# A change to a kernel

A Trainium2 kernel in raw Bass. Each change is traced through the code before it is run; then its result is given, and at the end why.

## The inputs

From the reference program:

~~~python
D_MODEL = 1024
BATCH = 1
SEQ = 512
DEPTH = 1
NSA_HEADS = 8
NSA_KV_GROUPS = 2
NSA_HEAD_DIM = 64
CMP_LEN = 32
CMP_STRIDE = 16
CMP_HIDDEN = 256
SEL_BLOCK = 64
SEL_TOPK = 16
WINDOW = 512
MLA_HEADS = 8
MLA_NOPE = 64
MLA_ROPE = 32
MLA_V = 64
MLA_Q_RANK = 384
MLA_KV_RANK = 256
ROPE_THETA = 10000.0
D_FF = 4 * D_MODEL
Q_BLOCK = 128
EPS = 1e-6
FORCE_BONUS = 1000.0
NSA_HG = NSA_HEADS // NSA_KV_GROUPS
NSA_Q_DIM = NSA_HEADS * NSA_HEAD_DIM
NSA_KV_DIM = NSA_KV_GROUPS * NSA_HEAD_DIM
IN_SPLITS = (NSA_Q_DIM, NSA_KV_DIM, NSA_KV_DIM, NSA_KV_DIM, NSA_KV_DIM, NSA_KV_DIM, NSA_KV_DIM,
             3 * NSA_HEADS, MLA_Q_RANK, MLA_KV_RANK, MLA_ROPE, D_MODEL, D_MODEL)
IN_DIM = sum(IN_SPLITS)
CHUNK = 64
HEAD_SIZE = 64
D_RWKV = D_MODEL
N_RWKV_HEADS = D_RWKV // HEAD_SIZE
D_CONV = D_MODEL
CONV_WIDTH = 31
D_DECAY_LORA = 64
D_AAA_LORA = 64
D_GATE_LORA = 128
D_FF_2 = 4 * D_MODEL
N_BRANCHES = 2
RMS_EPS = 1e-6
LN_EPS = 1e-5
GN_EPS = 64e-5
DECAY_OFFSET = 0.5
def setup_inputs(seed=0):
    out = dict(first_inputs(seed))
    for name, value in second_inputs(seed + 1).items():
        if name != "x":
            out[name + "_2"] = value
    return out
def setup_inputs(seed=0):
    import zlib
    import numpy as np
    out = dict(_drawn_inputs(seed))
    spreads = {}
    factors = {'b_ada': 2.791,
     'g_mix': 4.188,
     'pe_ck': 8.0,
     'pe_cv': 5.324,
     'g_cq': 8.0,
     'g_ckv': 7.805,
     'b_gate_2': 3.369,
     'aaa_a0_2': 3.689,
     'k_k_2': 28.258,
     'ln_x_g_2': 3.965,
     'ln_x_b_2': 8.0,
     'conv_b_2': 4.483,
     'conv_ln_g_2': 3.225,
     'conv_ln_b_2': 8.0,
     'norm_ff_g_2': 3.212}
    for name, (base, spread) in spreads.items():
        noise = np.random.default_rng([zlib.crc32(name.encode()), seed]).standard_normal(out[name].shape)
        drawn = base * np.exp(spread * noise) if base else spread * noise
        out[name] = __import__('jax').numpy.asarray(drawn.astype(out[name].dtype))
    for name, factor in factors.items():
        out[name] = (out[name] * factor).astype(out[name].dtype)
    return out
~~~

## The kernel

This version passes the check below. Parts that the changes do not touch are left out, as marked.

~~~python
from contextlib import ExitStack
import numpy as np
import concourse.bass as bass
from concourse import mybir
F32 = mybir.dt.float32
F32R = mybir.dt.float32r
ACT = mybir.ActivationFunctionType
ALU = mybir.AluOpType
AXIS = mybir.AxisListType.X
P = 128
S = 512
D = 1024
KT = D // P
TT = S // P
DFF = 4 * D
NCH = DFF // D
H, G, DH = 8, 2, 64
HG = H // G
CL, CS, CHID = 32, 16, 256
NC = S // CS - CL // CS + 1
LP = CL * DH // P
MH, NOPE, ROPE, MV = 8, 64, 32, 64
DQK = NOPE + ROPE
QR, KVR = 384, 256
EPS = 1e-6
BIG = 1e30
SLOPES = [2.0 ** (-8.0 * h / H) for h in range(1, H + 1)]
RH, RN = 16, 64
CH = 64
NCK = S // CH
LEVELS = 5
CONV = 31
LORA = 64
LN_EPS, GN_EPS = 1e-5, 64e-5
DECAY = float(np.exp(np.float32(-0.5)))
NBANK = 7
OBANK = 7
NRAW, NHL = 4, 2
RAW_FIRST, RAW_CK = 7, 6
EARLY = 3
def vec_columns():
    names = [("c", 8), ("b_ada", 48), ("g_mix", 8), ("g_cq", 3), ("g_ckv", 2), ("g_mlp", 8), ("g_final", 8),
             ("pe_ck", LP), ("pe_cv", LP), ("w_ck2", 256), ("w_cv2", 128), ("norm_mix_g_2", 8), ("b_gate_2", 16), ("mu_rkv_2", 24),
             ("mu_lora_2", 24), ("decay_w0_2", 8), ("aaa_a0_2", 8), ("k_k_2", 8), ("k_a_2", 8), ("r_k_2", 8), ("ln_x_g_2", 8),
             ("ln_x_b_2", 8), ("conv_w_2", CONV * 8), ("conv_b_2", 8), ("conv_ln_g_2", 8), ("conv_ln_b_2", 8),
             ("norm_ff_g_2", 8), ("norm_final_g_2", 8)]
    at, n = {}, 0
    for name, w in names:
        at[name] = n
        n += w
    return at, n
VEC, NVEC = vec_columns()
AHEAD = [("z", 11), ("z", 4), ("z", 12), ("z", 5), ("z", 13), ("z", 14), ("z", 15)]
FRONT = [("z", 10), ("bkv", 0), ("z", 7), ("bkv", 1), ("ck", 0, 0), ("ss", "cq"), ("ck", 0, 1), ("z", 9), ("root", "cq"), ("ck", 0, 2), ("ck", 0, 3),
         ("z", 6), ("norm", "cq"), ("ck", 1, 0), ("ck", 1, 1), ("ck", 1, 2), ("z", 8), ("kc",), ("ck", 1, 3), ("gt",), ("vt", 0), ("vt", 1),
         ("ss", "ckv"), ("z", 0), ("root", "ckv"), ("vc",), ("norm", "ckv")]
INSIDE = [("z", 1), ("z", 2), ("z", 3)]
Q_PARTS = {2 * TT * i + q: (f, 2 * q, 2 * q + 2) for i, f in enumerate(INSIDE) for q in range(4)}
CK_PARTS = LP // 4
Z_LATE = [f for f in FRONT if f[0] == "z"] + INSIDE
def ada_beside(f):
    n = Z_LATE.index(f)
    return [("ada", 2, n)] if n < KT else []
def begun(m):
    return min(m + 2, len(AHEAD))
# ... lines 66 to 85 left out
def mlp_order():
    order = [(1, 0)]
    for c in range(1, NCH):
        order += [(1, c), (2, c - 1)]
    return order + [(2, NCH - 1)]
def mlp_blocks(n):
    out = []
    for half, c in mlp_order():
        for m in range(KT):
            out += [("split", (f"fc{half}", n, c, m))] + ([("raw", ("ada", 5, m))] if (n, half, c) == (1, 1, 0) else [])
    return out
def parts(what, n):
    return [("part", what, KT * i // n, KT * (i + 1) // n) for i in range(n)]
def tile_ahead(j):
    k, r, v, g = (parts(what, 4) for what in (("rkv", j, 1), ("rkv", j, 0), ("rkv", j, 2), ("glu", j, 1)))
    return (k + [("lw2", j)] + r[:2] + [("mix", j, 1), ("scan", j)] + r[2:] + [("la2", j)] + v[:2] + [("mix", j, 0), ("kk", j)]
            + v[2:3] + [("lg2", j)] + v[3:] + [("kkss", j)] + g[:1] + [("mix", j, 2)] + g[1:2] + [("kkb", j)] + g[2:3] + [("bonus", j)]
            + g[3:] + [("at", j)])
def first_tile():
    v, g1, g0 = (parts(what, 1) for what in (("rkv", 0, 2), ("glu", 0, 1), ("glu", 0, 0)))
    k, r = parts(("rkv", 0, 1), KT), parts(("rkv", 0, 0), KT)
    normed = [("norm2", i) for i in range(KT)]
    last0, own0, last1, own1 = (parts(("lora", i, half), 1) for i in range(2) for half in (1, 0))
    return ([("scale", 0, 1)] + k[:-1] + r[:1] + k[-1:] + r[1:4] + [("factor", 1)] + normed[:2] + [("mix", 0, 1)] + normed[2:5] + r[4:]
            + normed[5:] + [("factor", 0), ("mix", 0, 0), ("scale", 0, 0)] + last0 + [("scale", 1, 1)] + own0
            + [("xn", 0), ("scale", 1, 0), ("hidden", 0)] + last1 + [("xput", 0)] + [("lw2", 0), ("la2", 0)] + own1 + [("scan", 0), ("hidden", 1), ("kk", 0)]
            + v + [("lg2", 0), ("kkss", 0), ("mix", 0, 2)] + g1 + [("kkb", 0)] + g0 + [("bonus", 0), ("at", 0), ("re", 0)])
# ... lines 113 to 117 left out
        def slot(taps):
            got = [ahead.pop(0)] if ahead else []
            while ahead and ahead[0][0] != "part":
                got.append(ahead.pop(0))
            return got + [("conv", j, taps)]
# ... lines 123 to 151 left out
GATES_IN = 5
POOL_F = 6
KK_EPS = 1e-12
RKV_SLOT = {1: 0, 0: 1, 2: 0}
IN_BANKS = ("lw2", "la2", "lg2", "kkss", "bonus", "tok", "mb", "mk", "inv", "akv", "ip", "iy", "tav", "rr", "pt", "qq", "st", "gnm", "gnv", "kkb", "gnb")
BLOCKS = weight_blocks()
BLOCK_AT = {what: b for b, (_, what) in enumerate(BLOCKS)}
def raw_slots():
    slot, turn, before = [], [], []
# ... lines 161 to 173 left out
RAW_SLOT, RAW_TURN, RAW_BEFORE = raw_slots()
SPLIT_AT = {}
# ... lines 176 to 178 left out
SPLITS = list(SPLIT_AT)
def place(s):
    return s if s < len(AHEAD) else (s - len(AHEAD)) % NHL
def place_before(s):
    return s - NHL if s >= len(AHEAD) + NHL else s - len(AHEAD)
NSA_UNITS = [(2 * m + i, qt, br) for m in range(H // 2) for qt in range(TT) for br in (1, 2) for i in range(2)]
PAIR_STEPS = 2 * TT
MLA_UNITS = [(2 * m + i, qt, None) for m in range(MH // 2) for qt in range(TT) for i in range(2)]
UNITS = {"nsa": NSA_UNITS, "mla": MLA_UNITS}
TOGETHER = {"nsa": 2, "mla": 2}
LAGS = {"nsa": (3, 4), "mla": (3, 4)}
PROBS = {tag: TOGETHER[tag] * (lag_t + 1) for tag, (lag_t, _) in LAGS.items()}
TURNED = {tag: TOGETHER[tag] * (lag_o - lag_t + 1) for tag, (lag_t, lag_o) in LAGS.items()}
# ... lines 192 to 194 left out
    both = lambda i: list(range(n * i, n * i + n))
# ... lines 196 to 208 left out
def attention_order(tag):
    for kind, us in attention_steps(tag):
        if kind == "Q" or kind[0] == "C":
            yield kind, us
            continue
        for u in us:
            yield kind, u
def attention_banks(tag):
    for kind, u in attention_order(tag):
        if kind == "Q" and u[2] == KT:
            yield u[0]
        elif kind in ("S", "PT"):
            yield kind, tag, u
        elif kind in ("CS", "CT"):
            yield from ((kind, tag, u, i) for i in range(2))
def bank_order():
    out = [("ss", "mix"), ("rb", "mix")] + AHEAD
    for f in FRONT:
        if f[0] == "ck":
            if f[2] == CK_PARTS - 1:
                out += [("ckh", f[1], ht) for ht in range(2)]
        elif f[0] not in ("bkv", "root"):
            out.append(("rb", f[1]) if f[0] == "norm" else f)
    out += list(attention_banks("nsa")) + [("ada", 2)]
    out += [("uq", h) for h in range(MH)] + [("uk", i) for i in range(MH // 2)] + [("uv", t) for t in range(TT)]
    out += list(attention_banks("mla"))
    out += [("gate", m) for m in range(9)] + [("ada", 3)] + [("gate", m) for m in range(9, 16)]
    for m in range(KT):
        out += [("on", m), ("om", m)] + ([("ada", 4)] if m == 0 else [])
    out += [("wo", m) for m in range(KT)]
    out += [("ss", "mlp"), ("rb", "mlp")]
    for half, c in mlp_order():
        for m in range(KT):
            out += [(f"fc{half}", 1, c, m)] + ([("ada", 5)] if (half, c, m) == (1, 1, 0) else [])
    out += [("ss", "final"), ("ss", "mix2")]
    for f in rwkv_order():
        if f[0] == "part" and f[3] == KT:
            if f[1] == ("rkv", 0, 0):
                out += [("rb", "mix2"), ("rb", "final")]
            out.append(f[1])
        elif f[0] in IN_BANKS:
            out.append(f)
    pr = [("pr", m) for m in range(KT)]
    out += [("convmean",)] + pr[:2] + [("ss", "conv"), pr[2], ("rb", "conv")] + pr[3:] + [("pc", m) for m in range(KT)]
    out += [("wo2", m) for m in range(KT)]
    second = [(f"fc{half}", 2, c, m) for half, c in mlp_order() for m in range(KT)]
    out += [("ss", "ff2"), second[0], ("rb", "ff2")] + second[1:]
    return out + [("ss", "final2"), ("rb", "final2")]
BANK_ORDER = bank_order()
FILL = {name: n for n, name in enumerate(BANK_ORDER)}
def bank_places():
    bank, turn, used, at = {}, {}, [0] * NBANK, [0] * 6
# ... lines 261 to 277 left out
        bank[name], turn[name] = b, used[b]
        used[b] += 1
    return bank, turn
BANK, TURN = bank_places()
LAST_BESIDE = [name for name in BANK_ORDER[:FILL["CS", "nsa", 0, 0]] if BANK[name] == NBANK - 1][-1]
def obank(pair):
    return OBANK - pair % 2
BLOCK_LAST = {}
# ... lines 286 to 288 left out
NORMS = [("mix", KT), ("cq", 3), ("ckv", 2), ("mlp", KT), ("final", KT), ("mix2", KT), ("conv", KT), ("ff2", KT),
         ("final2", KT)]
SQ_AT = {}
# ... lines 292 to 296 left out
SUM_OF = {"mix": 0, "mlp": 0, "final": 0, "mix2": 1, "conv": 0, "ff2": 1, "final2": 0}
ADD_AT = {e: n for n, e in enumerate(e for e in SQ_AT if e[0] in SUM_OF and e[1])}
SQ_SLOTS = [e for e in SQ_AT if e[0] not in SUM_OF or e[1]]
SQ_SLOT = {e: n for n, e in enumerate(SQ_SLOTS)}
def split_order():
    out = [("mix", k) for k in range(KT)] + [("cq", k) for k in range(3)] + [("ckv", k) for k in range(2)]
    out += [("y", m) for m in range(KT)] + [("mlp", k) for k in range(KT)]
    out += [("hid", 1, c, m) for c in range(NCH) for m in range(KT)]
    out += [("early2", k) for k in range(KT)] + [("mix2", k) for k in range(KT)] + [("conv", k) for k in range(KT)]
    out += [("y2", m) for m in range(KT)] + [("early", k) for k in range(KT)] + [("ff2", k) for k in range(KT)]
    return out + [("hid", 2, c, m) for c in range(NCH) for m in range(KT)]
SPLIT_EVENTS = split_order()
EVENT = {name: n for n, name in enumerate(SPLIT_EVENTS)}
NTMP = 3
ADA_AT = {what: n for n, what in enumerate(what for _, what in BLOCKS if what[0] == "ada")}
# ... lines 312 to 332 left out
def rwkv_constants():
    i, t = np.arange(P)[:, None], np.arange(P)[None, :]
    same = i // CH == t // CH
    own = lambda m: np.where(i < CH, m[:, :CH], m[:, CH:])
    out = [own(i < t), same & (i <= t), np.broadcast_to(np.arange(S) % CH > 0, (P, S))]
    for lv in range(LEVELS + 1):
        b = 1 << lv
        joins = (i // (2 * b) == t // (2 * b)) & (i // b % 2 == 0) & (t // b % 2 == 1)
        out.append(own(joins if lv == 0 else joins.T))
    out.append(own(i == t))
    out.append(i // RN == t // RN)
    return np.concatenate(out, 1).astype(np.float32)
CONSTS = {"rw": (1 + LEVELS + 1 + 1) * CH + 2 * P + S, "eye_ones": 2 * P + H // 2, "alibi": S, "cmpb": TT * NC, "causal": S, "rope": S}
def build_program(nc, io):
    x_in, vec_in, w_in, out = io["x"], io["vec"], io["w"], io["out"]
    ctx = ExitStack()
    with ctx:
        def sb(name, shape, dt=F32, at=ctx):
            return at.enter_context(nc.sbuf_tensor(name, shape, dt))
        def sem(name):
            return ctx.enter_context(nc.semaphore(name))
# ... lines 354 to 356 left out
        eye, ones = eye_ones[:, 0:P], eye_ones[:, P:2 * P]
# ... lines 358 to 361 left out
        ah = sb("ah", [P, 2, KT, S], F32R)
        tmp = sb("tmp", [P, NTMP, S])
        sq = sb("sq", [P, 2, S])
        sq_sum = sb("sq_sum", [P, 2, S])
        rs = sb("rs", [P, 2 * TT + len(NORMS) + KT])
        mod = sb("mod", [P, 48])
        modg = sb("modg", [P, 2 * KT])
        sb("to_line", [P, 32])
        psum = ctx.enter_context(nc.psum_tensor("psum", [P, 8, S], F32))
# ... lines 371 to 410 left out
        spread_x = [qT[:, i, :] for i in range(4)] + [ksd[:, i, :] for i in range(G)] + [kwd[:, i, :] for i in range(G)]
        mod_sum = [mod_sums[:, i, :] for i in range(2)]
# ... lines 413 to 423 left out
            bkv = sb("bkv", [P, 2, LP, G * NC], F32, at)
# ... lines 425 to 427 left out
        with ExitStack() as at:
            taken = [0]
            def work(name, cols):
                taken[0] += cols
                return sb(name, [P, cols], F32, at)
            def both(name, cols):
                return [work(f"{name}{hh}", cols)[:, :].rearrange("p (t n) -> p t n", t=TT) for hh in range(2)]
            rw = work("rw", CONSTS["rw"])
# ... lines 436 to 476 left out
            coh = sb("coh", [P, 2, KT, S], F32R, at)
            aoh = sb("aoh", [P, 2, KT, S], F32R, at)
            sg2 = sb("sg2", [P, 16, S], F32, at)
        ao_kept = nc.dram_tensor("ao_kept", (KT, P, S), F32, kind="Internal").ap()
        x_kept = nc.dram_tensor("x_kept", (P, KT * S), F32, kind="Internal").ap()
        with ExitStack() as at:
            hidden = [sb(f"hidden{i}", [P, 2, KT, S], F32R, at) for i in range(2)]
        x_loaded = [sem(f"x_loaded{i}") for i in range(KT // 2)]
        vec_loaded, vec_rest_loaded = sem("vec_loaded"), sem("vec_rest_loaded")
        mod_taken, mod_summed, mod_ready, x_scaled = sem("mod_taken"), sem("mod_summed"), sem("mod_ready"), sem("x_scaled")
        const_loaded = {n: sem(f"{n}_loaded") for n in CONSTS}
        w_loaded = [sem(f"w_loaded{i}") for i in range(NRAW + RAW_FIRST + RAW_CK)]
        raw_used = sem("raw_used")
        hi_done, lo_done = sem("hi_done"), sem("lo_done")
        filled = sem("filled")
        emptied = [sem(f"emptied{i}") for i in range(NBANK)]
        dve_step, act_step = sem("dve_step"), sem("act_step")
        sq_ready, sq_used, sq_added = sem("sq_ready"), sem("sq_used"), sem("sq_added")
        root_done, rs_ready = sem("root_done"), sem("rs_ready")
        pre_split, hi_ready, hl_ready = sem("pre_split"), sem("hi_ready"), sem("hl_ready")
# ... lines 497 to 522 left out
        def bank(name):
            return psum[:, BANK[name], :]
        def wait_filled(eng, name):
            eng.wait_ge(filled, FILL[name] + 1)
        def wait_emptied(eng, name):
            eng.wait_ge(emptied[BANK[name]], TURN[name] + 1)
        def emptied_by(ins, name):
            ins.then_inc(emptied[BANK[name]], 1)
        def roots(name):
            return rs[:, TT:2 * TT] if name == "mix2" else rs[:, 0:TT]
        def vcol(name, k=0, n=1):
            return vec[:, VEC[name] + k:VEC[name] + k + n]
        def wait_loaded(eng, what):
            b = BLOCK_AT[what]
            eng.wait_ge(w_loaded[RAW_SLOT[b]], 16 * (RAW_TURN[b] + 1))
        def raw_of(what):
            n = RAW_SLOT[BLOCK_AT[what]]
            if n < NRAW:
                return raw[:, n, :]
            return raw_first[:, n - NRAW, :] if n < NRAW + RAW_FIRST else raw_ck[:, n - NRAW - RAW_FIRST, :]
        def hi_weight(n):
            return whi[:, n, :] if n < NHL else (w_ahead if n < NHL + 3 else w_ahead2)[:, 2 * ((n - NHL) % 3), :]
        def lo_weight(n):
            return wlo[:, n, :] if n < NHL else (w_ahead if n < NHL + 3 else w_ahead2)[:, 2 * ((n - NHL) % 3) + 1, :]
        def spare(i):
            return ftok.rearrange("p t h a n -> p (t h a n)") if i == 0 else tav.rearrange("p t a h n -> p (t a h n)")
        def ada_sum(s):
            return {2: sq_sum, 3: sq, 4: sq, 5: sq_sum}[s][:, 0:2, :].rearrange("p a n -> p (a n)")
        def merge_gate(m):
            return (sg_in if m < GATES_IN else sg2)[:, m, :]
        def state(c):
            return qs[:, 0, :] if c == 1 else st[:, c, :]
        block = ctx.enter_context(nc.Block())
        @block.sync
        def _(sp):
# ... lines 558 to 563 left out
            for b, (kind, what) in enumerate(BLOCKS):
                if what[0] == "ck" and RAW_TURN[b] == 0:
                    wait_filled(sp, AHEAD[-1])
                if RAW_BEFORE[b] is not None:
                    old_kind, old = BLOCKS[RAW_BEFORE[b]]
# ... lines 569 to 572 left out
                    elif old[0] == "mod":
                        sp.wait_ge(mod_taken, KT * old[1] + 4 * old[2] + 4)
                    elif old[0] == "ck" and old[2] < CK_PARTS - 1:
                        sp.wait_ge(raw_used, old[1] * (CK_PARTS - 1) + old[2] + 1)
                    else:
                        wait_filled(sp, ("ckh", old[1], 1))
                sp.dma_start(raw_of(what), w_in[b]).then_inc(w_loaded[RAW_SLOT[b]], 16)
                if what == ("mod", KT - 1, 1):
                    sp.dma_start(vec[:, first:], vec_in[:, first:]).then_inc(vec_rest_loaded, 16)
# ... lines 582 to 588 left out
        @block.gpsimd
        def _(pool):
            low = [0]
            def weights_ahead(n):
                while low[0] <= min(n, len(SPLITS) - 1):
                    s = low[0]
                    pool.wait_ge(hi_done, s + 1)
                    pool.tensor_tensor(lo_weight(place(s)), raw_of(SPLITS[s]), hi_weight(place(s)).bitcast(F32), ALU.subtract).then_inc(lo_done, 1)
                    low[0] += 1
            wait_emptied(pool, ("rb", "mix"))
            for m in range(KT):
                pool.tensor_tensor(spread_x[m], x[:, m, :], sq_sum[:, 1, :], ALU.mult).then_inc(x_scaled, 1)
                weights_ahead(min(m, len(AHEAD) - 1))
            weights_ahead(SPLIT_AT["rkv", 0, 1] - 1)
            weights_ahead(SPLIT_AT["rkv", 0, 1] + 1)
            wait_filled(pool, ("fc2", 1, NCH - 1, KT - 1))
            pool.memset(rkvp[:, :, 0:1], 0.0).then_inc(zeros_done, 1)
            pool.memset(upad[:, 0:CONV - 1], 0.0).then_inc(zeros_done, 1)
            pool.memset(ewall[:, :, 0:1], 1.0).then_inc(zeros_done, 1)
            weights_ahead(SPLIT_AT["rkv", 0, 1])
            for i in range(2):
                pool.memset(spare(i)[:, 0:1], 0.0).then_inc(zeros_done, 1)
            psteps = 0
            for f in rwkv_order():
# ... lines 613 to 616 left out
                elif kind == "norm2":
                    e = EVENT["mix2", j]
                    pool.wait_ge(hi_ready, e + 1)
                    pool.tensor_tensor(ah[:, 1, j, :], tmp[:, e % NTMP, :], ah[:, 0, j, :].bitcast(F32), ALU.subtract).then_inc(hl_ready, 1)
                elif kind == "kk":
                    pool.wait_ge(kmod_ready, j + 1)
# ... lines 623 to 660 left out
        def _(pe):
            fills = [0]
            def begin(name):
                assert FILL[name] == fills[0], (name, BANK_ORDER[fills[0]])
                fills[0] += 1
                free(name)
            def free(name):
                if TURN[name]:
                    pe.wait_ge(emptied[BANK[name]], TURN[name])
            def three(dst, w, wcols, a, k, first, last, a_moving=True):
                wh, wl = hi_weight(w)[:, wcols], lo_weight(w)[:, wcols]
                h_, l_ = a[:, 0, k], a[:, 1, k]
                if a_moving:
                    pe.matmul(dst, wh, h_, start=first, stop=False)
                    pe.matmul(dst, wh, l_, start=False, stop=False)
                    return pe.matmul(dst, wl, h_, start=False, stop=last)
                pe.matmul(dst, h_, wh, start=first, stop=False)
                pe.matmul(dst, l_, wh, start=False, stop=False)
                return pe.matmul(dst, h_, wl, start=False, stop=last)
            def product(name, what, a, kts, col0=0, event=None):
                s = SPLIT_AT[what]
                pe.wait_ge(lo_done, s + 1)
                begin(name)
                for i, k in enumerate(kts):
                    if event is not None:
                        pe.wait_ge(hl_ready, EVENT[event + (i,)] + 1)
                    mm = three(bank(name), place(s), slice(col0 + i * P, col0 + i * P + P), a, k, i == 0, i == len(kts) - 1)
                mm.then_inc(filled, 1)
            def ada(s):
                begin(("ada", s))
                pe.wait_ge(ada_used, KT * (s - 1))
                for n in range(KT):
                    mm = pe.matmul(bank(("ada", s))[:, n:n + 1], ada_sum(s)[:, n * P:n * P + P], ones[:, 0:1], start=True, stop=True)
                mm.then_inc(filled, 1)
            def product_pair(names, a, event, lag=2):
                for name in names:
                    pe.wait_ge(lo_done, SPLIT_AT[name] + 1)
                    begin(name)
                for i in range(KT + lag):
                    if i < KT:
                        pe.wait_ge(hl_ready, EVENT[event + (i,)] + 1)
                    for name, k in zip(names, (i, i - lag)):
                        if 0 <= k < KT:
                            mm = three(bank(name), place(SPLIT_AT[name]), slice(k * P, k * P + P), a, k, k == 0, k == KT - 1)
                            if k == KT - 1:
                                mm.then_inc(filled, 1)
            def sum_squares(name):
                for k in range(dict(NORMS)[name]):
                    sum_step(name, k)
# ... lines 710 to 724 left out
            def sum_total(name):
                begin(("ss", name))
                pe.wait_ge(sq_added, ADD_AT[name, KT - 1] + 1)
                for t in range(TT):
                    mm = pe.matmul(bank(("ss", name))[:, t:t + 1], sq_sum[:, SUM_OF[name], t * P:t * P + P], ones[:, 0:1],
                                   start=True, stop=True)
                mm.then_inc(filled, 1)
            def spread(name):
                begin(("rb", name))
                pe.wait_ge(rs_ready, [n for n, _ in NORMS].index(name) + 1)
                for t in range(TT):
                    mm = pe.matmul(bank(("rb", name))[:, t * P:t * P + P], roots(name)[:, t:t + 1].to_broadcast([P, P]), eye, start=True, stop=True)
                mm.then_inc(filled, 1)
            def attention(tag, units, at):
                base = {"nsa": 0, "mla": len(NSA_UNITS)}[tag]
                probs, turned, scores, values = at
                for kind, us in attention_steps(tag):
# ... lines 742 to 756 left out
                    if kind == "CT":
                        pe.wait_ge(c_ready, us + 1)
                        for i in range(2):
                            begin(("CT", tag, us, i))
                            for qt in range(TT):
                                mm = pe.transpose(bank(("CT", tag, us, i))[0:NC, qt * P:qt * P + P], cp[:, i, qt, :], eye)
                            mm.then_inc(filled, 1)
                        continue
                    if kind == "CO":
# ... lines 766 to 777 left out
                    if kind == "Q":
# ... lines 779 to 785 left out
                        if k1 == KT:
                            assert FILL[what] == fills[0], what
                            fills[0] += 1
                            mm.then_inc(filled, 1)
                        continue
                    h0, qt, br = units[us[0]]
                    if kind == "S":
                        for u in us:
                            begin(("S", tag, u))
                        for u in us:
                            q, k, w = scores(*units[u])
                            pe.matmul(bank(("S", tag, u))[:, 0:w], q, k, start=True, stop=True).then_inc(filled, 1)
                    elif kind == "PT":
                        for u in us:
                            begin(("PT", tag, u))
                            pe.wait_ge(p_ready, base + u + 1)
                            for kt, (_, n) in enumerate(values(*units[u])):
                                mm = pe.transpose(bank(("PT", tag, u))[0:n, kt * P:kt * P + P],
                                                  probs[:, u % PROBS[tag], kt * P:kt * P + n], eye)
                            mm.then_inc(filled, 1)
                    else:
                        for u in us:
# ... lines 808 to 823 left out
            def compressed_hidden(kv, q):
                if q == 0:
                    for ht in range(2):
                        free(("ckh", kv, ht))
                    pe.wait_ge(bkv_ready, kv + 1)
                wait_loaded(pe, ("ck", kv, q))
                w = raw_of(("ck", kv, q))
                for ht in range(2):
# ... lines 832 to 834 left out
                                       bkv[:, kv, lp, :], start=lp == 0, stop=lp == LP - 1)
                    if q == CK_PARTS - 1:
                        assert FILL["ckh", kv, ht] == fills[0]
                        fills[0] += 1
                        mm.then_inc(filled, 1)
                    elif ht == 1:
                        mm.then_inc(raw_used, 1)
            def sum_mod(m):
                pe.wait_ge(mod_taken, KT * m + KT)
                for i in range(2):
                    mm = pe.matmul(psum[:, OBANK, 2 * m + i:2 * m + i + 1], mod_sum[m % 2][:, i * P:i * P + P], ones[:, 0:1], start=True, stop=True)
                mm.then_inc(mod_summed, 1)
            def ahead(e, k):
                name = AHEAD[e]
                if k == 0:
                    pe.wait_ge(lo_done, SPLIT_AT[name] + 1)
                    free(name)
                pe.wait_ge(hl_ready, EVENT["mix", k] + 1)
                mm = three(bank(name), place(SPLIT_AT[name]), slice(k * P, k * P + P), ah, k, k == 0, k == KT - 1)
                if k == KT - 1:
                    assert FILL[name] == fills[0], name
                    fills[0] += 1
                    mm.then_inc(filled, 1)
            pe.wait_ge(const_loaded["eye_ones"], 16)
            sum_total("mix")
# ... lines 860 to 871 left out
            for f in FRONT:
# ... lines 873 to 881 left out
                elif kind == "vt":
                    begin(f)
                    wait_emptied(pe, ("z", (7, 9)[f[1]]))
                    for t in range(TT):
                        mm = pe.transpose(bank(f)[:, t * P:t * P + P], vT[:, f[1], t * P:t * P + P], eye)
                    mm.then_inc(filled, 1)
                elif kind == "gt":
                    begin(f)
                    wait_emptied(pe, ("z", 10))
                    for t in range(TT):
                        mm = pe.transpose(bank(f)[:, t * 32:t * 32 + 32], gT[:, t * P:t * P + P], eye[0:32, 0:32])
                    mm.then_inc(filled, 1)
                elif kind == "kc":
                    begin(f)
                    for ht in range(2):
                        wait_emptied(pe, ("ckh", 0, ht))
                        mm = pe.matmul(bank(f)[:, 0:G * NC], vcol("w_ck2", ht * P, P), hid[:, 0, ht, :], start=ht == 0, stop=ht == 1)
                    mm.then_inc(filled, 1)
                elif kind == "vc":
                    begin(f)
                    for g in range(G):
                        for ht in range(2):
                            wait_emptied(pe, ("ckh", 1, ht))
                            mm = pe.matmul(bank(f)[0:NC, g * DH:g * DH + DH], hid[:, 1, ht, g * NC:g * NC + NC],
                                           vcol("w_cv2", ht * DH, DH), start=ht == 0, stop=ht == 1)
                    mm.then_inc(filled, 1)
            def nsa_scores(h, qt, br):
                rows = slice(64 * (h % 2), 64 * (h % 2) + 64)
                q = qT[rows, h // 2, qt * P:qt * P + P]
                return q, (ksd, kwd)[br - 1][rows, h // HG, 0:qt * P + P], qt * P + P
            def nsa_values(h, qt, br):
                g = h // HG
                return [(vtok[:, br - 1, kt, g * DH:g * DH + DH], P) for kt in range(qt + 1)]
# ... lines 915 to 932 left out
            def mla_scores(h, qt, br):
                return qcat[0:DQK, h, qt * P:qt * P + P], kcat[0:DQK, h, 0:qt * P + P], qt * P + P
            def mla_values(h, qt, br):
                return [(vm[:, kt, h * MV:h * MV + MV], P) for kt in range(qt + 1)]
# ... lines 937 to 1148 left out
            for k in range(KT):
                pe.wait_ge(conv_done, k + 1)
                mm = pe.matmul(bank(("convmean",)), ones, x[:, k, :], start=k == 0, stop=k == KT - 1)
            mm.then_inc(filled, 1)
            pe.wait_ge(ao_ready, KT)
            for m in range(KT):
# ... lines 1155 to 1163 left out
            for m in range(EARLY):
# ... lines 1165 to 1167 left out
                for k in range(KT):
# ... lines 1169 to 1172 left out
                    if m == 0:
                        pe.wait_ge(hl_ready, EVENT["early", k] + 1)
                    mm = three(bank(what), place(SPLIT_AT[what]), slice(k * P, k * P + P), hidden[1], k, k == 0, k == KT - 1)
                assert FILL[what] == fills[0], what
                fills[0] += 1
                mm.then_inc(filled, 1)
            mlp(2, ("ff2",), ("final2",))
            spread("final2")
        @block.scalar
        def _(act):
            split = [0]
            def weights_ahead(n):
                while split[0] <= min(n, len(SPLITS) - 1):
                    s = split[0]
                    if SPLITS[s][0] == "lora":
                        act.wait_ge(lora_scaled, 1 + 2 * SPLITS[s][1] + (1 - SPLITS[s][2]))
                    else:
                        wait_loaded(act, SPLITS[s])
                    if s >= len(AHEAD):
                        act.wait_ge(filled, BLOCK_LAST[SPLITS[place_before(s)]] + 1)
                    act.activation(hi_weight(place(s)), raw_of(SPLITS[s]), ACT.Copy).then_inc(hi_done, 1)
                    split[0] += 1
            def squares(name, src, wait):
                for k in range(dict(NORMS)[name]):
                    wait(k)
                    square(name, k, src[:, k, :])
            def square(name, k, src, scale=1.0):
                if name in SUM_OF and k == 0:
                    dst = sq_sum[:, SUM_OF[name], :]
                    for nm, _ in NORMS[:[nm for nm, _ in NORMS].index(name)]:
                        if SUM_OF.get(nm) == SUM_OF[name]:
                            wait_filled(act, ("ss", nm))
                else:
                    n = SQ_SLOT[name, k]
                    dst = sq[:, n % 2, :]
                    if n >= 2:
# ... lines 1209 to 1211 left out
                        elif old[1] == dict(NORMS)[old[0]] - 1:
                            wait_filled(act, ("ss", old[0]))
                        else:
                            used = sum(1 for q, kk in SQ_SLOTS[:n - 1] if q not in SUM_OF and kk < dict(NORMS)[q] - 1)
                            act.wait_ge(sq_used, used)
                act.activation(dst, src, ACT.Square, scale=scale).then_inc(sq_ready, 1)
            def root(name):
                wait_emptied(act, ("ss", name))
                act.activation(roots(name), roots(name), ACT.Sqrt).then_inc(root_done, 1)
            def high(event, dst, bias=0.0):
                n = EVENT[event]
                act.wait_ge(pre_split, n + 1)
                act.activation(dst, tmp[:, n % NTMP, :], ACT.Identity, bias=bias).then_inc(hi_ready, 1)
            def empty(name, dst, src=None, **kw):
                wait_filled(act, name)
                emptied_by(act.activation(dst, bank(name) if src is None else src, kw.pop("func", ACT.Copy), **kw), name)
            act.wait_ge(const_loaded["eye_ones"], 16)
            act.activation(rs[:, 2 * TT:2 * TT + 1], ones[:, 0:1], ACT.Sqrt)
            squares("mix", x, lambda k: act.wait_ge(x_loaded[k // 2], 16))
            root("mix")
            weights_ahead(0)
            empty(("rb", "mix"), sq_sum[:, 1, :])
            weights_ahead(1)
            for m in range(KT):
                n = EVENT["mix", m]
                act.wait_ge(x_scaled, m + 1)
                act.wait_ge(mod_ready, 2 * m + 2)
                if n >= NTMP:
                    act.wait_ge(hl_ready, n - NTMP + 1)
                act.activation(tmp[:, n % NTMP, :], spread_x[m], ACT.Identity, bias=mod[:, m:m + 1], scale=modg[:, m:m + 1]).then_inc(pre_split, 1)
                high(("mix", m), ah[:, 0, m, :])
                weights_ahead(begun(m + 1) - 1)
            latent = {"cq": (0, 3), "ckv": (3, 2)}
            for f in AHEAD + FRONT:
                kind = f[0]
                if kind == "ss":
# ... lines 1248 to 1393 left out
            def final_squares(k):
                wait_emptied(act, ("fc2", 1, NCH - 1, k))
                square("final", k, x[:, k, :])
                square("mix2", k, x[:, k, :], scale=vcol("g_final", k))
                high(("early2", k), ah[:, 0, k, :])
            def final2_squares(k):
                wait_emptied(act, ("fc2", 2, NCH - 1, k))
                square("final2", k, x[:, k, :])
# ... lines 1402 to 1571 left out
        def _(dve):
            steps = [0]
            def step(ins):
                steps[0] += 1
                ins.then_inc(dve_step, 1)
                dve.wait_ge(dve_step, steps[0])
            def mean_square(name, n, eps=EPS):
                wait_filled(dve, ("ss", name))
                emptied_by(dve.tensor_scalar(rs[:, 0:TT], bank(("ss", name))[:, 0:TT], 1.0 / n, eps, ALU.mult, ALU.add), ("ss", name))
            def add_square(name, k):
                dve.wait_ge(sq_ready, SQ_AT[name, k] + 1)
                if k > 1:
                    dve.wait_ge(sq_added, ADD_AT[name, k - 1] + 1)
                total = sq_sum[:, SUM_OF[name], :]
                dve.tensor_tensor(total, total, sq[:, SQ_SLOT[name, k] % 2, :], ALU.add).then_inc(sq_added, 1)
            def inverse_root(name):
                dve.wait_ge(root_done, [n for n, _ in NORMS].index(name) + 1)
                dve.reciprocal(roots(name), roots(name)).then_inc(rs_ready, 1)
            def spread_used(name):
                c = 2 * TT + [n for n, _ in NORMS].index(name)
                emptied_by(dve.tensor_copy(rs[:, c:c + 1], bank(("rb", name))[:, 0:1]), ("rb", name))
            def low(event, dst_hi, dst_lo, bias=0.0):
                n = EVENT[event]
                dve.wait_ge(hi_ready, n + 1)
                dve.scalar_tensor_tensor(dst_lo, tmp[:, n % NTMP, :], bias, dst_hi.bitcast(F32), ALU.add,
                                         ALU.subtract).then_inc(hl_ready, 1)
            def slot(event):
                n = EVENT[event]
                if n >= NTMP:
                    dve.wait_ge(hl_ready, n - NTMP + 1)
                return tmp[:, n % NTMP, :]
            def normed(name, n, src, gain, dst, k0, tiles, bias=None, used=True):
                mean_square(name, n)
                inverse_root(name)
                normalize_tiles(name, src, gain, dst, k0, tiles, bias, used)
            def normalize_tiles(name, src, gain, dst, k0, tiles, bias=None, used=True):
                wait_filled(dve, ("rb", name))
                for k in range(tiles + 1):
                    if k < tiles:
                        dve.scalar_tensor_tensor(slot((name, k)), src[:, k, :], gain(k), bank(("rb", name)), ALU.mult,
                                                 ALU.mult).then_inc(pre_split, 1)
                    if k:
                        low((name, k - 1), dst[:, 0, k0 + k - 1, :], dst[:, 1, k0 + k - 1, :], bias(k - 1) if bias else 0.0)
                if used:
                    spread_used(name)
            def ada_take(s, k):
                what = ("ada", s, k)
                n = ADA_AT[what]
                wait_loaded(dve, what)
                if k == 0:
                    if s == 4:
                        wait_filled(dve, ("ada", 3))
                    ins = dve.tensor_scalar(ada_sum(s), raw_of(what), vcol("c", k), None, ALU.mult)
                else:
                    dve.wait_ge(ada_used, n)
                    ins = dve.scalar_tensor_tensor(ada_sum(s), raw_of(what), vcol("c", k), ada_sum(s), ALU.mult, ALU.add)
                ins.then_inc(ada_used, 1)
            def ada_done(s):
                wait_filled(dve, ("ada", s))
                emptied_by(dve.tensor_tensor(mod[:, KT * s:KT * s + KT], bank(("ada", s))[:, 0:KT], vcol("b_ada", KT * s, KT), ALU.add),
                           ("ada", s))
            def take_mod(m, k):
                if k % 4 == 0:
                    wait_loaded(dve, ("mod", m, k // 4))
                w, total = raw_of(("mod", m, k // 4))[:, k % 4 * 2 * P:k % 4 * 2 * P + 2 * P], mod_sum[m % 2]
                if k == 0:
                    if m >= 2:
                        dve.wait_ge(mod_summed, m - 1)
                    ins = dve.tensor_scalar(total, w, vcol("c", k), None, ALU.mult)
                else:
                    dve.wait_ge(mod_taken, KT * m + k)
                    ins = dve.scalar_tensor_tensor(total, w, vcol("c", k), total, ALU.mult, ALU.add)
                ins.then_inc(mod_taken, 1)
            def mod_tile(m):
                dve.wait_ge(mod_summed, m + 1)
                both = psum[:, OBANK, 2 * m:2 * m + 2]
                dve.tensor_tensor(mod[:, m:m + 1], both[:, 0:1], vcol("b_ada", m), ALU.add).then_inc(mod_ready, 1)
                dve.scalar_tensor_tensor(modg[:, m:m + 1], both[:, 1:2], mod[:, KT + m:KT + m + 1], vcol("g_mix", m), ALU.add,
                                         ALU.mult).then_inc(mod_ready, 1)
            for k in range(1, KT):
                add_square("mix", k)
            dve.wait_ge(vec_loaded, 16)
            step(dve.tensor_scalar(mod[:, KT:2 * KT], vcol("b_ada", KT, KT), 1.0, None, ALU.add))
            for k in range(KT):
                if k == 2:
                    mean_square("mix", D)
                if k == 4:
                    inverse_root("mix")
                take_mod(0, k)
            for m in range(KT):
                if m == 0:
                    mod_tile(m)
                for k in range(KT if m + 1 < KT else 0):
                    take_mod(m + 1, k)
                    if m and k == 1:
                        mod_tile(m)
                    if k == 4:
                        low(("mix", m), ah[:, 0, m, :], ah[:, 1, m, :])
                if m == KT - 1:
                    mod_tile(m)
                    low(("mix", m), ah[:, 0, m, :], ah[:, 1, m, :])
            dve.wait_ge(vec_rest_loaded, 16)
            for f in FRONT:
                kind = f[0]
                if kind == "z":
                    for what in ada_beside(f):
                        ada_take(*what[1:])
                elif kind == "bkv":
                    kv = f[1]
                    wait_emptied(dve, ("z", 4 + kv))
# ... lines 1682 to 1694 left out
                    normalize_tiles("cq", zd, lambda k: vcol("g_cq", k), cqh, 0, 3)
                elif f == ("norm", "ckv"):
                    normalize_tiles("ckv", zd[:, 3:5, :], lambda k: vcol("g_ckv", k), cqh, 3, 2)
            def attention(tag, units, probs, st, bias, slope, gate):
# ... lines 1699 to 1701 left out
                def normalize(u):
                    h, qt, br = units[u]
                    w = qt * P + P
                    dve.wait_ge(exp_done, base + u + 1)
                    total, inv = st[:, u % PROBS[tag], 1:2], st[:, u % PROBS[tag], 2:3]
                    step(dve.reciprocal(inv, total))
                    pr = probs[:, u % PROBS[tag], 0:w]
                    if gate is None:
                        ins = dve.tensor_scalar(pr, pr, inv, None, ALU.mult)
                    else:
                        ins = dve.tensor_scalar(pr, pr, inv, gate(h, qt, br), ALU.mult, ALU.mult)
                    ins.then_inc(p_ready, 1)
                for kind, u in attention_order(tag):
                    if kind == "CS":
# ... lines 1716 to 1724 left out
                        dve.scalar_tensor_tensor(cparts, cm[:, :].unsqueeze(2).to_broadcast([P, 2 * TT, NC]), 1e25, cparts, ALU.min,
                                                 ALU.subtract).then_inc(cneg_ready, 1)
                        continue
                    if kind == "CN":
# ... lines 1729 to 1748 left out
                        emptied_by(dve.tensor_tensor_reduce(probs[:, u % PROBS[tag], 0:w], bank(("S", tag, u))[:, 0:w], bias(qt, br),
                                                            slope(h), 1e25, ALU.add, ALU.min, st[:, u % PROBS[tag], 0:1]), ("S", tag, u))
# ... lines 1751 to 1763 left out
            def nsa_bias(qt, br):
                return alibi[:, S - P - qt * P:S]
# ... lines 1766 to 1827 left out
                                step(dve.tensor_tensor(sq[:, e % 2, :], sq[:, e % 2, :], bank(("rb", "ff2")), ALU.mult))
# ... lines 1829 to 1860 left out
            def normed_in_place(name, gain):
                mean_square(name, D)
                inverse_root(name)
                wait_filled(dve, ("rb", name))
                for k in range(KT):
                    dve.scalar_tensor_tensor(x[:, k, :], x[:, k, :], vcol(gain, k), bank(("rb", name)), ALU.mult, ALU.mult).then_inc(xn_ready, 1)
                spread_used(name)
# ... lines 1868 to 1913 left out
                        step(dve.tensor_copy(sq[:, 0, :], bank(("rb", "mix2"))))
# ... lines 1915 to 2090 left out
            def gated(name, m):
                i = m if name == "pr" else 8 + m
                wait_emptied(dve, ("gate2", i))
                wait_filled(dve, (name, m))
                emptied_by(dve.tensor_tensor(merge_gate(i), bank((name, m)), merge_gate(i), ALU.mult), (name, m))
# ... lines 2096 to 2135 left out
def tiles_of(w):
    k, n = w.shape
    return w.reshape(k // P, P, n).transpose(1, 0, 2).reshape(P, -1)
def columns_of(v):
    return v.reshape(-1, P).T
def padded(a, n=D):
    return a if a.shape[1] == n else np.concatenate([a, np.zeros((P, n - a.shape[1]), a.dtype)], 1)
# ... lines 2143 to 2196 left out
def kernel(**inputs):
# ... lines 2198 to 2218 left out
    both = np.concatenate([w["decay_w2_2"], w["aaa_a2_2"]], 0)
# ... lines 2220 to 2223 left out
    io = {n: nc.dram_tensor(f"in_{n}", a.shape, F32, kind="ExternalInput").ap() for n, a in arrays.items()}
    io["out"] = nc.dram_tensor("out", (P, KT * S), F32, kind="ExternalOutput").ap()
# ... lines 2226 to 2230 left out
~~~

## The check

Each version is built for the chip and then run in the instruction-level simulator with its race detector on. The run must end, and the outputs must be finite and agree with the reference within bounds. A version can fail by a data race, a semaphore race, a deadlock, NaN or inf, wrong values, a read of memory that it has not written, or a refusal by the build. The simulator fills memory that was never written with NaN and refuses most reads of bytes that still belong to an earlier tile.

## Change 1, to the kernel above

~~~diff
--- before.py
+++ after.py
@@ -483,7 +483,8 @@
             hidden = [sb(f"hidden{i}", [P, 2, KT, S], F32R, at) for i in range(2)]
         x_loaded = [sem(f"x_loaded{i}") for i in range(KT // 2)]
         vec_loaded, vec_rest_loaded = sem("vec_loaded"), sem("vec_rest_loaded")
-        mod_taken, mod_summed, mod_ready, x_scaled = sem("mod_taken"), sem("mod_summed"), sem("mod_ready"), sem("x_scaled")
+        mod_taken, mod_summed, mod_ready = sem("mod_taken"), sem("mod_summed"), sem("mod_ready")
+        x_first, x_scaled = sem("x_first"), sem("x_scaled")
         const_loaded = {n: sem(f"{n}_loaded") for n in CONSTS}
         w_loaded = [sem(f"w_loaded{i}") for i in range(NRAW + RAW_FIRST + RAW_CK)]
         raw_used = sem("raw_used")
@@ -595,10 +596,15 @@
                     pool.wait_ge(hi_done, s + 1)
                     pool.tensor_tensor(lo_weight(place(s)), raw_of(SPLITS[s]), hi_weight(place(s)).bitcast(F32), ALU.subtract).then_inc(lo_done, 1)
                     low[0] += 1
+            weights_ahead(1)
             wait_emptied(pool, ("rb", "mix"))
             for m in range(KT):
-                pool.tensor_tensor(spread_x[m], x[:, m, :], sq_sum[:, 1, :], ALU.mult).then_inc(x_scaled, 1)
-                weights_ahead(min(m, len(AHEAD) - 1))
+                e = EVENT["mix", m]
+                pool.wait_ge(hi_ready, e + 1)
+                pool.tensor_tensor(ah[:, 1, m, :], tmp[:, e % NTMP, :], ah[:, 0, m, :].bitcast(F32), ALU.subtract).then_inc(hl_ready, 1)
+                if m + 2 < KT:
+                    pool.tensor_tensor(spread_x[m + 2], x[:, m + 2, :], sq_sum[:, 1, :], ALU.mult).then_inc(x_scaled, 1)
+                weights_ahead(min(m + 2, len(AHEAD) - 1))
             weights_ahead(SPLIT_AT["rkv", 0, 1] - 1)
             weights_ahead(SPLIT_AT["rkv", 0, 1] + 1)
             wait_filled(pool, ("fc2", 1, NCH - 1, KT - 1))
@@ -1229,12 +1235,14 @@
             act.activation(rs[:, 2 * TT:2 * TT + 1], ones[:, 0:1], ACT.Sqrt)
             squares("mix", x, lambda k: act.wait_ge(x_loaded[k // 2], 16))
             root("mix")
-            weights_ahead(0)
+            weights_ahead(1)
             empty(("rb", "mix"), sq_sum[:, 1, :])
-            weights_ahead(1)
             for m in range(KT):
                 n = EVENT["mix", m]
-                act.wait_ge(x_scaled, m + 1)
+                if m < 2:
+                    act.wait_ge(x_first, m + 1)
+                else:
+                    act.wait_ge(x_scaled, m - 1)
                 act.wait_ge(mod_ready, 2 * m + 2)
                 if n >= NTMP:
                     act.wait_ge(hl_ready, n - NTMP + 1)
@@ -1633,14 +1641,16 @@
             def take_mod(m, k):
                 if k % 4 == 0:
                     wait_loaded(dve, ("mod", m, k // 4))
-                w, total = raw_of(("mod", m, k // 4))[:, k % 4 * 2 * P:k % 4 * 2 * P + 2 * P], mod_sum[m % 2]
+                w, total = raw_of(("mod", m, k // 4))[:, k % 4 * 2 * P:k % 4 * 2 * P + 2 * P], psum[:, OBANK, S // 2:S // 2 + 2 * P]
+                if k == KT - 1 and m >= 2:
+                    dve.wait_ge(mod_summed, m - 1)
+                if m or k:
+                    dve.wait_ge(mod_taken, KT * m + k)
                 if k == 0:
-                    if m >= 2:
-                        dve.wait_ge(mod_summed, m - 1)
                     ins = dve.tensor_scalar(total, w, vcol("c", k), None, ALU.mult)
                 else:
-                    dve.wait_ge(mod_taken, KT * m + k)
-                    ins = dve.scalar_tensor_tensor(total, w, vcol("c", k), total, ALU.mult, ALU.add)
+                    into = mod_sum[m % 2] if k == KT - 1 else total
+                    ins = dve.scalar_tensor_tensor(into, w, vcol("c", k), total, ALU.mult, ALU.add)
                 ins.then_inc(mod_taken, 1)
             def mod_tile(m):
                 dve.wait_ge(mod_summed, m + 1)
@@ -1659,17 +1669,14 @@
                     inverse_root("mix")
                 take_mod(0, k)
             for m in range(KT):
-                if m == 0:
-                    mod_tile(m)
-                for k in range(KT if m + 1 < KT else 0):
-                    take_mod(m + 1, k)
-                    if m and k == 1:
+                for k in range(KT if m + 1 < KT else 2):
+                    if m + 1 < KT:
+                        take_mod(m + 1, k)
+                    if m == 0 and k < 2:
+                        wait_filled(dve, ("rb", "mix"))
+                        dve.tensor_tensor(spread_x[k], x[:, k, :], bank(("rb", "mix")), ALU.mult).then_inc(x_first, 1)
+                    if k == 1:
                         mod_tile(m)
-                    if k == 4:
-                        low(("mix", m), ah[:, 0, m, :], ah[:, 1, m, :])
-                if m == KT - 1:
-                    mod_tile(m)
-                    low(("mix", m), ah[:, 0, m, :], ah[:, 1, m, :])
             dve.wait_ge(vec_rest_loaded, 16)
             for f in FRONT:
                 kind = f[0]
~~~

### Trace

1. The hunks in order.
 - Semaphores: `x_first` is new; `x_scaled` remains.
 - Pool: `weights_ahead(1)` moves to the front; the low half of mix (`ah[:, 1, m, :]`, `hl_ready`) comes to this engine; `spread_x[2..7]` stay here, `spread_x[0..1]` leave.
 - ACT: `weights_ahead(1)` precedes `empty(("rb","mix"))`; the mix loop waits on `x_first` for m < 2 and on `x_scaled >= m - 1` afterwards.
 - `take_mod`: the running total moves from `mod_sum[m % 2]` in SBUF to `psum[:, OBANK, 256:512]`; only k = 7 writes `mod_sum[m % 2]`. The `mod_summed` wait moves from k = 0 to k = 7.
 - DVE loop: DVE reads bank ("rb","mix") for `spread_x[0..1]`, `mod_tile(m)` always comes at k = 1, and the `low` calls go.

2. Counts for x. DVE increments `x_first` to 1 and 2; ACT waits for 1 at m = 0 and 2 at m = 1. Pool at m = 0 writes `spread_x[2]` and makes `x_scaled` 1; ACT at m = 2 waits for 1. Pool at m = 5 writes `spread_x[7]`, count 6; ACT at m = 7 waits for 6. The guard `m + 2 < KT` stops there. The counts agree.

3. Does the Pool/ACT handshake form a cycle? Pool first needs `hi_done` 2; ACT supplies it through `weights_ahead(1)` before emptying rb, then Pool passes `wait_emptied`. Pool m = 0 waits `hi_ready >= 1`; ACT m = 0 needs `x_first` 1 and `mod_ready` 2, both from DVE. Pool then needs `hi_done` 3, which ACT gives by `weights_ahead(begun(1) - 1)`, index 2. At m = 3 the Pool asks for index 5 and ACT gives `begun(4) - 1` = 5. At m = 7 both clamp to 6. Slot reuse: ACT m = 3 waits `hl_ready >= 1`, incremented by Pool at m = 0, before `tmp[:, 0, :]` is overwritten. No cycle appears. The PE calls around `sum_mod` and the DMA block order are in left-out lines; nothing is assumed about them.

4. Can `hl_ready` now be met by the wrong increments? Pool makes the first eight, DVE later makes those of cq. The cq tiles come from z products, and `ahead(e, 7)` waits `hl_ready >= 8`, so the printed consumer of mix demands all eight Pool increments before a z result exists. The removed DVE `low` took its waits along, and Pool's `hi_ready >= e + 1` replaces them. Closed.

5. Are the new operands legal? `tensor_scalar` writes fp32 to PSUM from SBUF weights. `scalar_tensor_tensor` takes `w` from SBUF and `total` from PSUM: one PSUM tensor input, with the column of c as a pointer scalar. The Trainium skill's PSUM page allows 4-byte VectorE writes and one tensor input from PSUM. Columns 256 to 511 lie inside the 512-column bank. The k = 0 write precedes every read, since k = 1 waits `mod_taken >= 8m + 1`. The k = 7 step reads PSUM and writes SBUF. All legal.

6. Is `mod_sum[m % 2]` free at k = 7? For m = 2 the wait is `mod_summed >= 1`, so `sum_mod(0)` has finished reading buffer 0. For m = 7 it is `mod_summed >= 6`, so `sum_mod(5)` has finished with buffer 1. That move is sound for the SBUF buffer.

7. Is the PSUM bank free, though? `sum_mod(m)` writes `psum[:, OBANK, 2 * m + i:2 * m + i + 1]`, also bank 7, across 128 partitions (a 128-column stationary slice). Take m = 0. DVE completes `take_mod(0, 7)`, `mod_taken` = 8. PE is waiting with `pe.wait_ge(mod_taken, KT * m + KT)`, value 8, and may start two matmuls into columns 0 and 1. DVE goes to `take_mod(1, 0)`: the `mod_summed` condition needs k = 7, so its only order wait is `mod_taken >= 8 * 1 + 0` = 8, the same value. It then writes columns 256 to 511 of bank 7. Once that weight block has landed, nothing separates the two.

8. Does a later wait order them? The first DVE wait on `sum_mod(0)` is in `mod_tile(0)`, `mod_summed >= 1`, reached only after `take_mod(1, 0)` and `take_mod(1, 1)`. So a write, and then a read and write, of bank 7 stand unordered with the PE write. Middle trip m = 3: after `mod_taken` = 32, `sum_mod(3)` and `take_mod(4, 0)` start on the same value; `mod_tile(3)` comes after k = 1. Last such trip m = 6: `sum_mod(6)` on 56 against `take_mod(7, 0)` on 56. For `sum_mod(7)` no further `take_mod` exists.

9. Do disjoint columns save it? The bytes never overlap, and a `start=True` matmul clears written bits, not DVE data, so the arithmetic would come out right if the accesses were merely interleaved. But the Trainium skill's PSUM page says a TensorE write and a VectorE access in the same bank and quadrant at once raise a collision even at disjoint columns, with the VectorE write mostly dropped. Both span all quadrants, so this is an unordered bank conflict. Before the change the total was in SBUF, and bank 7 was read by DVE only after `mod_summed >= m + 1` and rewritten by PE only after the next 8 takes.

10. The second shared bank: ACT's `empty(("rb","mix"), sq_sum[:, 1, :])` reads it after `wait_filled`, and the new DVE multiply reads the same bank after `wait_filled` alone. Two reads race no data, but the same page counts two readers as a collision too. Can PE refill it before DVE has read, since only ACT increments `emptied`? Any `ahead` matmul waits `hl_ready >= 1`, hence ACT mix 0, hence `mod_ready >= 2` from `mod_tile(0)`, issued behind both multiplies on DVE's FIFO queue. No overwrite follows.

11. Weighing. Handshakes, counts and operand rules close. The fault met on the way is bank 7: from m = 0 to 6 DVE's new running total and PE's `sum_mod` are released by the same semaphore value with no mutual order. The rb bank read by two engines is a weaker companion, and is possible earlier. Values would probably survive in a plain interleaving, so the expected failure is the detector reporting a PSUM bank conflict; the remaining doubt is whether disjoint columns are reported.

Verdict before the run: it fails with a data race (chance of passing: 30 in 100).

### Result

The version failed with a data race.

~~~text
PsumBankConflict: PSUM bank conflict (core 0): PE WRITE(psum) and the earlier DVE WRITE(psum) both use PSUM bank 7, partitions 0-31, and nothing orders them: the earlier instruction is DVE instruction #19 and engine PE is only synchronized with DVE instructions through #18.
Prior Instruction I-17663 : DVE TensorScalarPtr wait:S[mod_taken]>=8 out=[dt.float32@psum_set+3840:[[4096, 128], [1, 256]]] in=[dt.float32@raw_first_set:[[7168, 128], [1, 256]], dt.float32@vec_set:[[917, 128], [1, 1]]] op0=AluOpType.mult reverse0=False op1=AluOpType.bypass reverse1=False apply_transpose=False is_tensor_scalar_addr=False is_scalar_tensor_tensor=False is_tensor_tensor_scan=False negate_second_output=False  update:S[mod_taken]++1
Current Instruction I-1493 :  PE Matmult wait:S[mod_taken]>=8 out=[dt.float32@psum_set+3584:[[4096, 128], [1, 1]]] in=[dt.float32@eye_ones_set+128:[[260, 128], [1, 1]], dt.float32@mod_sums_set:[[512, 128], [1, 128]]] start_tensor_calc=True stop_tensor_calc=True tile_size=(128, 128) tile_position=(0, 0) 
~~~

## Trying a fix

Steps 7 and 8 found this fault. The message's DVE instruction #19 is `take_mod(1, 0)`; the PE Matmult is `sum_mod(0)`, and both wait `mod_taken` >= 8. The repair takes `mod_summed >= m` before each new PSUM total. Step 10's companion needs an order too. The removed `low` had also put DVE behind Pool's reads of `sq_sum`, which `ada_take(2, 0)` overwrites.

~~~diff
--- before.py
+++ after.py
@@ -1643,6 +1643,6 @@
                     wait_loaded(dve, ("mod", m, k // 4))
                 w, total = raw_of(("mod", m, k // 4))[:, k % 4 * 2 * P:k % 4 * 2 * P + 2 * P], psum[:, OBANK, S // 2:S // 2 + 2 * P]
-                if k == KT - 1 and m >= 2:
-                    dve.wait_ge(mod_summed, m - 1)
+                if k == 0 and m:
+                    dve.wait_ge(mod_summed, m)
                 if m or k:
                     dve.wait_ge(mod_taken, KT * m + k)
@@ -1674,8 +1674,9 @@
                         take_mod(m + 1, k)
                     if m == 0 and k < 2:
-                        wait_filled(dve, ("rb", "mix"))
+                        wait_emptied(dve, ("rb", "mix"))
                         dve.tensor_tensor(spread_x[k], x[:, k, :], bank(("rb", "mix")), ALU.mult).then_inc(x_first, 1)
                     if k == 1:
                         mod_tile(m)
+            dve.wait_ge(x_scaled, KT - 2)
             dve.wait_ge(vec_rest_loaded, 16)
             for f in FRONT:
~~~

Each new total now follows the previous `sum_mod`, which also frees the SBUF buffer used at k = 7. The rb bank is read by ACT and then DVE, and `x_scaled` = 6 ends Pool's reads of `sq_sum` before `ada_take`. No added wait closes a printed cycle. The remaining risks are the left-out load order, since ACT needs two weight blocks before it empties rb, and an order lost with `low`. Chance of passing: 82 in 100.

The patched version passed the check.

The run confirms that the three changes together let the version pass, and the wait for `mod_summed >= m` is the one that orders the reported pair; it was not run on a chip. The patch cures the bank 7 fault, and gives up the overlap of `take_mod(m + 1, 0)` and `take_mod(m + 1, 1)` with `sum_mod(m)`. The `wait_emptied` and `x_scaled` changes were not tested alone; whether a load wait in left-out lines already held back `ada_take(2, 0)` stays open.

## Why change 1 failed

The deciding rule is that two engines may not use one PSUM bank and quadrant without an order between them. It comes from the message and the Trainium skill's PSUM page. Before the change the running total was in SBUF, and `mod_tile(m)` took bank 7 only after its `mod_summed` wait.

A chip would be harmed where the accesses overlap in time: the page records error 1004 and mostly dropped VectorE writes (not run).

The trace in hindsight. The forecast was right, and steps 7 and 8 decided it. The result settles step 11's doubt, that disjoint columns might go unreported. Step 10's second hazard, ACT and DVE both reading the ("rb", "mix") bank, was not reported and stays not run; the patched version removes it, because DVE now waits for ACT's emptying read. Step 4 followed the removed `low` through `hl_ready` alone: its `hi_ready` wait had also put DVE behind Pool's reads of `sq_sum[:, 1, :]`. Step 3 declared the left-out PE calls and DMA order instead of guessing at them.

To carry over. When a running total moves from SBUF into a PSUM bank that a matmul also writes, check that something orders every pair of accesses by the two engines to one quadrant of that bank, even at disjoint columns; two waits on the same semaphore value order nothing between their owners.
